# A change to a kernel

A Trainium2 kernel in Tile for eight cores. Each change is traced through the code before it is run; then its result is given, and at the end why.

## The inputs

From the reference program:

~~~python
D_MODEL = 1024
BATCH = 1
SEQ = 256
DEPTH = 1
CHUNK = 64
N_META = 16
META_PAD = CHUNK - N_META
ATTN_HEADS = 8
ATTN_KV_HEADS = 2
ATTN_GROUP = ATTN_HEADS // ATTN_KV_HEADS
ATTN_HEAD_DIM = 64
ATTN_WIDTH = ATTN_HEADS * ATTN_HEAD_DIM
KV_WIDTH = ATTN_KV_HEADS * ATTN_HEAD_DIM
WINDOW = 128
WINDOW_CHUNKS = WINDOW // CHUNK
N_PREV = WINDOW_CHUNKS - 1
RET_HEADS = 4
RET_HEAD_DIM = 128
RET_WIDTH = RET_HEADS * RET_HEAD_DIM
MIX_WIDTH = ATTN_WIDTH + RET_WIDTH
IN_WIDTH = ATTN_WIDTH + 2 * KV_WIDTH + 4 * RET_WIDTH
N_EXPERTS = 32
TOP_K = 4
D_FF = D_MODEL
SWIGLU_LIMIT = 7.0
SWIGLU_ALPHA = 1.702
NORM_EPS = 1e-5
NEG_INF = -1e30
kernel_name = "hybrid_swa_retention_moe_block"
_drawn_inputs = setup_float32
def setup_float32(seed: int = 0) -> dict:
    key = jax.random.key(0)
    ks = jax.random.split(key, 20)
    f32 = jnp.float32
    nrm = lambda k, shape, s: (jax.random.normal(k, shape, f32) * s)
    return {
        "x": nrm(ks[0], (BATCH, SEQ, D_MODEL), 1.0),
        "meta_tokens": nrm(ks[1], (N_META, D_MODEL), 1.0),
        "norm_mix_g": 1.0 + nrm(ks[2], (DEPTH, D_MODEL), 0.05),
        "w_in": nrm(ks[3], (DEPTH, D_MODEL, IN_WIDTH), D_MODEL ** -0.5),
        "q_norm_g": 1.0 + nrm(ks[4], (DEPTH, ATTN_HEAD_DIM), 0.05),
        "k_norm_g": 1.0 + nrm(ks[5], (DEPTH, ATTN_HEAD_DIM), 0.05),
        "attn_sinks": nrm(ks[6], (DEPTH, ATTN_HEADS), 0.5),
        "attn_out_g": 1.0 + nrm(ks[7], (DEPTH, ATTN_WIDTH), 0.05),
        "ret_norm_g": 1.0 + nrm(ks[8], (DEPTH, RET_WIDTH), 0.05),
        "w_out": nrm(ks[9], (DEPTH, MIX_WIDTH, D_MODEL), 0.5 * MIX_WIDTH ** -0.5),
        "norm_ffn_g": 1.0 + nrm(ks[10], (DEPTH, D_MODEL), 0.05),
        "router_w": nrm(ks[11], (DEPTH, D_MODEL, N_EXPERTS), D_MODEL ** -0.5),
        "router_b": nrm(ks[12], (DEPTH, N_EXPERTS), 0.01),
        "w_gate_up": nrm(ks[13], (DEPTH, N_EXPERTS, D_MODEL, 2 * D_FF), D_MODEL ** -0.5),
        "b_gate_up": nrm(ks[14], (DEPTH, N_EXPERTS, 2 * D_FF), 0.01),
        "w_down": nrm(ks[15], (DEPTH, N_EXPERTS, D_FF, D_MODEL), 0.5 * D_FF ** -0.5),
        "b_down": nrm(ks[16], (DEPTH, N_EXPERTS, D_MODEL), 0.01),
    }
def setup_float32(seed=0):
    import zlib
    import numpy as np
    out = dict(_drawn_inputs(seed))
    spreads = {}
    factors = {'attn_sinks': 64.0,
     'ret_norm_g': 3.329,
     'router_b': 11.629,
     'b_gate_up': 23.5,
     'b_down': 8.0,
     'q_norm_g': 2.968,
     'k_norm_g': 2.901,
     'attn_out_g': 2.759}
    for name, (base, spread) in spreads.items():
        noise = np.random.default_rng([zlib.crc32(name.encode()), seed]).standard_normal(out[name].shape)
        drawn = base * np.exp(spread * noise) if base else spread * noise
        out[name] = __import__('jax').numpy.asarray(drawn.astype(out[name].dtype))
    for name, factor in factors.items():
        out[name] = (out[name] * factor).astype(out[name].dtype)
    return out
def setup_inputs():
    return {k: jnp.asarray(v).astype(jnp.bfloat16) for k, v in setup_float32(0).items()}
~~~

## The kernel

This version passes the check below. Parts that the changes do not touch are left out, as marked.

~~~python
import numpy as np
import concourse.bass as bass
import concourse.tile as tile
from concourse import mybir
F32 = mybir.dt.float32
BF = mybir.dt.bfloat16
FH = mybir.dt.float16
ACT = mybir.ActivationFunctionType
ALU = mybir.AluOpType
AX = mybir.AxisListType
CORES = ("core_a", "core_b", "hbm")
GROUPS = [list(range(8))]
ET = mybir.EngineType
D = 1024
NM = 16
T = 256
NK = NM + T
C = 64
EPS = 1e-5
def input_shard_spec():
    return {
        "attn_sinks": (None, CORES),
        "attn_out_g": (None, CORES),
        "ret_norm_g": (None, ("core_a", "core_b")),
        "w_out": (None, None, CORES),
        "router_w": (None, CORES, None),
        "w_gate_up": (None, CORES, None, None),
        "b_gate_up": (None, CORES, None),
        "w_down": (None, CORES, None, None),
        "b_down": (None, CORES, None),
    }
def _table():
    tab = np.zeros((8, 128, 8), np.float32)
    p = np.arange(128)
    for c in range(8):
        h, half = c // 2, c % 2
        lg = np.log1p(-(2.0 ** (-5.0 - h)))
        ref = 128 * half
        tab[c, :, 0] = -(2.0 ** (-(c + 1)))
        tab[c, :, 1] = np.exp(lg * (ref - p)) * 128.0 ** -0.5
        tab[c, :, 2] = np.exp(lg * (ref - 128 - p)) * 128.0 ** -0.5 if half else 0.0
        tab[c, :NM, 3] = np.exp(lg * (ref + NM - p[:NM])) * 128.0 ** -0.5
        tab[c, :, 4] = np.exp(lg * p)
        tab[c, :, 5] = half
    return tab
def kernel(tc, ins, outs):
    nc = tc.nc
    tab_d = nc.inline_tensor(_table(), name="core_tab")
    out = outs[0]
    pid = nc.partition_id()
    head = pid // 2
    half = pid % 2
    kvh = pid // 4
    ds = bass.ds
    x = ins["x"]
    w_in = ins["w_in"]
    with tc.sbuf_pool(name="wts", bufs=24) as wp, tc.sbuf_pool(name="keep", bufs=1) as kp:
        identh = kp.tile([128, 128], FH, name="identh")
        identf = kp.tile([128, 128], F32, name="identf")
        ident = kp.tile([128, 128], BF, name="ident")
        ones = kp.tile([128, 128], BF, name="ones")
        tri = kp.tile([128, 128], BF, name="tri")
        iota = kp.tile([128, C], F32, name="iota")
        sel2 = kp.tile([2, 128], BF, name="sel2")
        mhalf = kp.tile([128, 8], F32, name="mhalf")
        xgT = kp.tile([128, 8, 4 * C], BF, name="xgT")
        ST = kp.tile([128, 2, 2, 128], BF, name="ST")
        combT = kp.tile([4, 2, 128], BF, name="combT")
        acc = kp.tile([128, 2, D], BF, name="acc")
        bgu = kp.tile([2, 2, 2 * D], BF, name="bgu")
        bdn = kp.tile([4, D], BF, name="bdn")
        gv = kp.tile([128, 32], F32, name="gv")
        wgu = {}
        wdn = {}
        with tc.sbuf_pool(name="pro", bufs=1) as pp, tc.psum_pool(name="pps", bufs=1) as ps:
            xs = pp.tile([128, 2, D], BF, name="xs")
            xm = pp.tile([NM, D], BF, name="xm")
            win = pp.tile([128, 8, 704], BF, name="win")
            vec = pp.tile([8, 128], BF, name="vec")
            vec2 = pp.tile([8, 128], BF, name="vec2")
            colq = pp.tile([64, 2], BF, name="colq")
            cola = pp.tile([64, 1], BF, name="cola")
            colr = pp.tile([128, 2], BF, name="colr")
            tab = pp.tile([128, 8], F32, name="tab")
            woR = pp.tile([128, 4, 128], BF, name="woR")
            woA = pp.tile([64, 8, 128], BF, name="woA")
            bias = pp.tile([128, 144 + NK], F32, name="bias")
            cmask = pp.tile([128, 2, 128], F32, name="cmask")
            rw = pp.tile([128, 32], BF, name="rw")
            rb = pp.tile([128, 32], BF, name="rb")
            snk = pp.tile([128, 1], BF, name="snk")
            order_all = tc.manual_schedule(engines={ET.PE, ET.Activation, ET.DVE, ET.Pool, ET.SP})
            order_all.__enter__()
            xv = x[0].rearrange("(b p) d -> p b d", p=128)
            wv = w_in[0].rearrange("(k p) c -> p k c", p=128)
            def load_in(o, w, s_):
                nc.sync.dma_start(out=win[:, :, o:o + w], in_=wv[:, :, ds(s_, w)])
            nc.sync.dma_start(out=xs[:, 0, :], in_=xv[:, 0, :])
            nc.sync.dma_start(out=vec[0:8, :], in_=ins["norm_mix_g"][0].rearrange("(k p) -> k p", p=128))
            nc.sync.dma_start(out=xs[:, 1, :], in_=xv[:, 1, :])
            nc.sync.dma_start(out=xm[:], in_=ins["meta_tokens"][:, :])
            load_in(64, 64, 512 + kvh * 64)
            load_in(0, 64, pid * 64)
            load_in(128, 64, 640 + kvh * 64)
            nc.sync.dma_start(out=tab[:], in_=tab_d[ds(pid, 1), :, :].rearrange("a p f -> p (a f)"))
            nc.sync.dma_start(out=colq[:, 0:1], in_=ins["q_norm_g"][0].unsqueeze(1))
            nc.sync.dma_start(out=colq[:, 1:2], in_=ins["k_norm_g"][0].unsqueeze(1))
            load_in(448, 128, 1280 + head * 128)
            load_in(576, 128, 768 + head * 128)
            nc.sync.dma_start(out=snk[:], in_=ins["attn_sinks"][0].partition_broadcast(128))
            load_in(192, 128, 1792 + head * 128)
            load_in(320, 128, 2304 + head * 128)
            nc.sync.dma_start(out=colr[:, 0:1], in_=ins["ret_norm_g"][0].unsqueeze(1))
            nc.sync.dma_start(out=cola[:], in_=ins["attn_out_g"][0].unsqueeze(1))
            nc.sync.dma_start(out=colr[:, 1:2], in_=ins["norm_ffn_g"][0, ds(pid * 128, 128)].unsqueeze(1))
            wo = ins["w_out"][0]
            nc.sync.dma_start(out=woR[:], in_=wo[512:1024, :].rearrange("(r p) c -> p r c", p=128))
            nc.sync.dma_start(out=woA[:], in_=wo[0:512, :].rearrange("(r p) c -> p r c", p=64))
            nc.sync.dma_start(out=vec2[:], in_=ins["norm_ffn_g"][0].rearrange("(k p) -> k p", p=128))
            nc.sync.dma_start(out=rw[:], in_=ins["router_w"][0])
            nc.sync.dma_start(out=rb[:], in_=ins["router_b"][0].partition_broadcast(128))
            nc.sync.dma_start(out=bgu[:], in_=ins["b_gate_up"][0].rearrange("(q e) f -> e q f", e=2))
            nc.sync.dma_start(out=bdn[:], in_=ins["b_down"][0])
            inflight = []
            def stream(**kw):
                d = nc.sync.dma_start(**kw)
                if len(inflight) >= 3:
                    tc.add_manual_dep(d.ins, inflight[-3].name, mybir.DependencyInfo(mybir.DependencyClass.Sync, mybir.DependencyReason.DATA), reason="stream")
                inflight.append(d.ins)
            for pr in range(2):
                es = (2 * pr, 2 * pr + 1)
                for k in range(8):
                    for e in es:
                        t = wp.tile([128, 2 * D], BF, name=f"wgu{e}_{k}", tag="w")
                        stream(out=t[:], in_=ins["w_gate_up"][0, e, k * 128:(k + 1) * 128, :])
                        wgu[e, k] = t
                for q in range(4):
                    for e in es:
                        wdn[e, q] = wp.tile([128, 8, 256], BF, name=f"wdn{e}_{q}", tag="w")
                    parts = ((0, 4), (4, 8)) if pr == 1 and q == 3 else ((0, 8),)
                    for k0, k1 in parts:
                        for e in es:
                            stream(out=wdn[e, q][:, k0:k1, :], in_=ins["w_down"][0, e, k0 * 128:k1 * 128, q * 256:(q + 1) * 256].rearrange("(k p) d -> p k d", p=128))
            mhalf0 = pp.tile([128, 1], F32, name="mhalf0")
            warm = pp.tile([128, 1], F32, name="warm")
            nc.vector.memset(mhalf0[:], 0.0)
            nc.scalar.activation(out=warm[:], in_=mhalf0[:], func=ACT.Exp)
            nc.gpsimd.memset(identh[:], 1.0)
            nc.gpsimd.affine_select(out=identh[:], in_=identh[:], pattern=[[-1, 128]], compare_op=ALU.is_equal, fill=0.0, base=0, channel_multiplier=1)
            nc.gpsimd.memset(mhalf[:], -0.5)
            nc.gpsimd.tensor_copy(out=ident[:], in_=identh[:])
            def rsqrt(dst, src, scale, n, p=128):
                tmp = pp.tile([p, n], F32, name="rs_tmp", tag="rs_tmp", bufs=4)
                nc.vector.tensor_scalar(out=tmp[:], in0=src, scalar1=scale, scalar2=EPS, op0=ALU.mult, op1=ALU.add)
                nc.gpsimd.tensor_tensor(out=dst, in0=tmp[:], in1=mhalf[0:p, 0:n], op=ALU.pow)
            xnT = pp.tile([128, 8, NK], FH, name="xnT")
            ss = pp.tile([128, 3], F32, name="ss")
            rstd = pp.tile([128, 3], F32, name="rstd")
            junk = pp.tile([128, D], BF, name="junk")
            jd = pp.tile([128, D], BF, name="jd")
            pv = ps.tile([128, 16], BF, name="pv", tag="B", bufs=2)
            xn = [pp.tile([128, D], FH, name=f"xn{i}") for i in range(3)]
            nc.scalar.activation(out=junk[:], in_=xs[:, 0, :], func=ACT.Square, accum_out=ss[:, 0:1])
            nc.scalar.activation(out=junk[0:NM, :], in_=xm[:], func=ACT.Square, accum_out=ss[0:NM, 2:3])
            nc.tensor.transpose(pv[:, 0:8], vec[:], ident[0:8, 0:8])
            nc.vector.scalar_tensor_tensor(out=jd[:], in0=xs[:, 1, :], scalar=1.0, in1=xs[:, 1, :], op0=ALU.mult, op1=ALU.mult, accum_out=ss[:, 1:2])
            rsqrt(rstd[:, 0:1], ss[:, 0:1], 1.0 / D, 1)
            nc.vector.tensor_copy(out=gv[:, 0:8], in_=pv[:, 0:8])
            rsqrt(rstd[:, 1:2], ss[:, 1:2], 1.0 / D, 1)
            nc.vector.tensor_scalar(out=xn[0][:], in0=xs[:, 0, :], scalar1=rstd[:, 0:1], scalar2=None, op0=ALU.mult)
            rsqrt(rstd[0:NM, 2:3], ss[0:NM, 2:3], 1.0 / D, 1, NM)
            nc.vector.tensor_scalar(out=xn[1][:], in0=xs[:, 1, :], scalar1=rstd[:, 1:2], scalar2=None, op0=ALU.mult)
            nc.vector.tensor_scalar(out=xn[2][0:NM, :], in0=xm[:], scalar1=rstd[0:NM, 2:3], scalar2=None, op0=ALU.mult)
            pt = [ps.tile([128, 8, 128], FH, name=f"pt{i}", tag="tp" if i < 2 else "A", bufs=2 if i < 2 else 4) for i in range(3)]
            for i, p in ((0, 128), (1, 128), (2, NM)):
                for k in range(8):
                    nc.tensor.transpose(pt[i][:, k, 0:p], xn[i][0:p, k * 128:(k + 1) * 128], identh[0:p, 0:p])
            for k in range(8):
                nc.scalar.activation(out=xnT[:, k, NM:NM + 128], in_=pt[0][:, k, :], func=ACT.Copy, scale=gv[:, k:k + 1])
            nc.vector.tensor_tensor(out=xnT[:, :, NM + 128:], in0=pt[1][:], in1=gv[:, 0:8].unsqueeze(2).to_broadcast([128, 8, 128]), op=ALU.mult)
            nc.vector.tensor_tensor(out=xnT[:, :, 0:NM], in0=pt[2][:, :, 0:NM], in1=gv[:, 0:8].unsqueeze(2).to_broadcast([128, 8, NM]), op=ALU.mult)
            nc.gpsimd.tensor_copy(out=identf[:], in_=identh[:])
            nc.gpsimd.iota(bias[:, 0:144], pattern=[[-1, 144]], base=NM, channel_multiplier=1, allow_small_or_imprecise_dtypes=True)
            nc.gpsimd.iota(bias[:, 144:], pattern=[[-1, NK]], base=NM + 128, channel_multiplier=1, allow_small_or_imprecise_dtypes=True)
            sq = pp.tile([128, 5, 64], F32, name="sq")
            nc.gpsimd.memset(sq[:, 2, :], 1.0)
            nc.gpsimd.memset(cmask[:], 1.0)
            nc.gpsimd.affine_select(out=cmask[:], in_=cmask[:], pattern=[[0, 2], [1, 128]], compare_op=ALU.is_ge, fill=0.0, base=0, channel_multiplier=-1)
            nc.vector.scalar_tensor_tensor(out=bias[:], in0=bias[:], scalar=-1.0, in1=bias[:], op0=ALU.mult, op1=ALU.max)
            qkg = pp.tile([64, 1], F32, name="qkg")
            nc.gpsimd.tensor_tensor(out=qkg[:], in0=colq[:, 0:1], in1=colq[:, 1:2], op=ALU.mult)
            nat = ps.tile([128, 2, 192], F32, name="nat", tag="A", bufs=4)
            natm = ps.tile([NM, 320], F32, name="natm", tag="A", bufs=4)
# ... lines 194 to 198 left out
            qn = pp.tile([128, 2, 64], F32, name="qn")
            qks = pp.tile([128, 5], F32, name="qks")
            qkr = pp.tile([128, 5], F32, name="qkr")
# ... lines 202 to 210 left out
            kn = pp.tile([128, 3, 64], F32, name="kn")
# ... lines 212 to 217 left out
            pk = ps.tile([128, NK], F32, name="pk", tag="B", bufs=2)
            pq = ps.tile([128, T], F32, name="pq", tag="B", bufs=2)
            krT = pp.tile([128, NK], FH, name="krT")
            qrT = pp.tile([128, 128], FH, name="qrT")
            qT = pp.tile([64, T], F32, name="qT")
            kT = pp.tile([64, NK], F32, name="kT")
            pqT = ps.tile([64, T], F32, name="pqT", tag="A", bufs=4)
            pkT = ps.tile([64, NK], F32, name="pkT", tag="A", bufs=4)
# ... lines 226 to 238 left out
            va = pp.tile([128, 3, 64], FH, name="va")
            snkf = pp.tile([128, 1], F32, name="snkf")
            nc.gpsimd.tensor_copy(out=snkf[:], in_=snk[:])
            nc.gpsimd.tensor_scalar(out=cmask[:, 0, :], in0=cmask[:, 0, :], scalar1=tab[:, 5:6], scalar2=None, op0=ALU.max)
            P = [None, None]
            l = pp.tile([128, 2], F32, name="l")
            pS = []
            for b in range(2):
                w = 144 if b == 0 else NK
                p_ = ps.tile([128, NK], F32, name="pS", tag="A", bufs=4)
                nc.tensor.matmul(p_[:, 0:w], lhsT=qT[:, b * 128:(b + 1) * 128], rhs=kT[:, 0:w], start=True, stop=True)
                pS.append(p_)
            pa = ps.tile([128, 3, 128], F32, name="pa", tag="tp", bufs=2)
# ... lines 252 to 254 left out
            nr = ps.tile([128, 2, 256], F32, name="nr", tag="B", bufs=2)
# ... lines 256 to 262 left out
            mx = pp.tile([128, 2], F32, name="mx")
            nm = pp.tile([128, 2], F32, name="nm")
            es_ = pp.tile([128, 2], F32, name="es")
            for b in range(2):
                w = 144 if b == 0 else NK
                sc = pp.tile([128, NK], F32, name="sc", tag="sc", bufs=2)
# ... lines 269 to 272 left out
                P[b] = pp.tile([128, NK], FH, name=f"P{b}")
# ... lines 274 to 276 left out
            at = pp.tile([128, 3, 128], BF, name="at")
# ... lines 278 to 280 left out
            vr = pp.tile([128, 3, 128], FH, name="vr")
            nc.scalar.copy(out=vr[:, 0:2, :], in_=nr[:, :, 0:128])
            nc.scalar.copy(out=vr[0:NM, 2, :], in_=natm[:, 192:320])
            pPT = ps.tile([128, 5, 128], FH, name="pPT", tag="tp", bufs=2)
# ... lines 285 to 288 left out
            pr_ = ps.tile([128, 128], F32, name="pr_", tag="B", bufs=2)
# ... lines 290 to 292 left out
            PT = pp.tile([128, 5, 128], FH, name="PT")
            nc.vector.tensor_copy(out=PT[:, 2:5, :], in_=pPT[:, 2:5, :])
            nc.scalar.copy(out=PT[0:NM, 0:2, :], in_=pPT[0:NM, 0:2, :])
            po = ps.tile([128, 2, 64], F32, name="po", tag="A", bufs=4)
# ... lines 297 to 301 left out
            grs = pp.tile([128, 128], F32, name="grs")
            th = pp.tile([128, 128], F32, name="th")
            nc.scalar.copy(out=grs[:], in_=gr)
            nc.scalar.activation(out=th[:], in_=grs[:], func=ACT.Tanh, scale=0.5)
            rsc = pp.tile([128, 128], F32, name="rsc")
            st = pp.tile([128, 6], F32, name="st")
            mv = pp.tile([128, 2], F32, name="mv")
            rr = pp.tile([128, 1], F32, name="rr")
# ... lines 310 to 313 left out
            rl = pp.tile([128, 2], F32, name="rl")
            nc.vector.tensor_tensor(out=l[:], in0=l[:], in1=es_[:], op=ALU.add)
            nc.vector.reciprocal(out=rl[:], in_=l[:])
            ao = pp.tile([128, 2, 64], F32, name="ao")
            nc.vector.tensor_tensor(out=ao[:], in0=po[:], in1=rl[:].unsqueeze(2).to_broadcast([128, 2, 64]), op=ALU.mult)
            sq2 = pp.tile([128, 2, 64], F32, name="sq2")
            as_ = pp.tile([128, 2], F32, name="as_")
            for b in range(2):
                nc.vector.scalar_tensor_tensor(out=sq2[:, b, :], in0=ao[:, b, :], scalar=1.0, in1=ao[:, b, :], op0=ALU.mult, op1=ALU.mult, accum_out=as_[:, b:b + 1])
            ar = pp.tile([128, 2], F32, name="ar")
            rsqrt(ar[:], as_[:], 1.0 / 64, 2)
            sg = pp.tile([128, 128], F32, name="sg")
            nc.vector.scalar_tensor_tensor(out=sg[:], in0=th[:], scalar=1.0, in1=grs[:], op0=ALU.add, op1=ALU.mult)
            rn = pp.tile([128, 128], F32, name="rn")
            nc.vector.scalar_tensor_tensor(out=rn[:], in0=rsc[:], scalar=mv[:, 0:1], in1=sg[:], op0=ALU.subtract, op1=ALU.mult)
            nc.vector.tensor_scalar(out=rn[:], in0=rn[:], scalar1=rr[:], scalar2=None, op0=ALU.mult)
            prT = ps.tile([128, 128], F32, name="prT", tag="B", bufs=2)
            nc.tensor.transpose(prT[:], rn[:], identf[:])
            gcol = pp.tile([128, 2], F32, name="gcol")
            nc.scalar.copy(out=gcol[:], in_=colr[:])
            acol = pp.tile([64, 1], F32, name="acol")
            nc.scalar.copy(out=acol[:], in_=cola[:])
            an = pp.tile([128, 2, 64], F32, name="an")
            nc.vector.tensor_tensor(out=an[:], in0=ao[:], in1=ar[:].unsqueeze(2).to_broadcast([128, 2, 64]), op=ALU.mult)
            rT = pp.tile([128, 128], FH, name="rT")
            nc.vector.tensor_scalar(out=rT[:], in0=prT[:], scalar1=gcol[:, 0:1], scalar2=0.5, op0=ALU.mult, op1=ALU.mult)
            paT = ps.tile([64, 2, 128], F32, name="paT", tag="A", bufs=4)
            for b in range(2):
                nc.tensor.transpose(paT[:, b, :], an[:, b, :], identf[:])
            aT = pp.tile([64, T], FH, name="aT")
# ... lines 344 to 349 left out
            t4 = pp.tile([128, 2, 8], F32, name="t4")
            nc.vector.memset(t4[:], 3.0e38)
            nc.vector.memset(acc[:], 0.0)
            xo = pp.tile([128, 2, 128], BF, name="xo")
            nc.vector.tensor_copy(out=xo[:], in_=xs[:, :, ds(pid * 128, 128)])
            gwr = pp.tile([128, 33], F32, name="gwr")
            nc.vector.tensor_scalar(out=gwr[:, 0:32], in0=rw[:], scalar1=gcol[:, 1:2], scalar2=None, op0=ALU.mult)
            nc.vector.memset(gwr[:, 32:33], 1.0)
            rbf = pp.tile([128, 32], F32, name="rbf")
            nc.vector.tensor_copy(out=rbf[:], in_=rb[:])
            pv2 = ps.tile([128, 16], BF, name="pv2", tag="B", bufs=2)
# ... lines 361 to 365 left out
            mixR = pp.tile([128, 8, 128], FH, name="mixR")
            mixA = pp.tile([64, 8, T], FH, name="mixA")
            with tc.collective(replica_groups=GROUPS, shared_outs=[mixR[:], mixA[:]], sems=2) as cc:
                i1 = cc.remote_dma_broadcast_einops(mixR[:], rT[:], remote_sem=cc.sems[0], repeat="R p f -> S p R f")
                i2 = cc.remote_dma_broadcast_einops(mixA[:], aT[:], remote_sem=cc.sems[1], repeat="R p f -> S p R f")
                cc.wait_inc(cc.sems[0], i1, acquire=[mixR[:]])
                cc.wait_inc(cc.sems[1], i2, acquire=[mixA[:]])
            phT = ps.tile([128, T], F32, name="phT", tag="A", bufs=4)
            phn = ps.tile([128, 2, 128], F32, name="phn", tag="A", bufs=4)
# ... lines 375 to 381 left out
            hT = pp.tile([128, T], F32, name="hT")
            nc.vector.tensor_copy(out=hT[:], in_=phT[:])
            hsq = pp.tile([128, T], F32, name="hsq")
            nc.scalar.activation(out=hsq[:], in_=phT[:], func=ACT.Square)
            pz = ps.tile([128, 2, 33], F32, name="pz", tag="B", bufs=2)
# ... lines 387 to 392 left out
            zp = pp.tile([128, 2, 33], F32, name="zp")
            nc.vector.tensor_copy(out=zp[:], in_=pz[:])
            hs = pp.tile([128, 2, 128], BF, name="hs")
            nc.scalar.copy(out=hs[:], in_=phn[:])
            nc.vector.tensor_copy(out=acc[:, :, ds(pid * 128, 128)], in_=hs[:])
            hall = pp.tile([128, 8, 2, 128], BF, name="hall")
            zall = pp.tile([128, 8, 66], F32, name="zall")
            with tc.collective(replica_groups=GROUPS, shared_outs=[hall[:], zall[:]], sems=2) as cc:
                i1 = cc.remote_dma_broadcast_einops(zall[:], zp[:].rearrange("p a b -> p (a b)"), remote_sem=cc.sems[0], repeat="R p f -> S p R f")
                i2 = cc.remote_dma_broadcast_einops(hall[:].rearrange("p r a b -> p r (a b)"), hs[:].rearrange("p a b -> p (a b)"), remote_sem=cc.sems[1], repeat="R p f -> S p R f")
                cc.wait_inc(cc.sems[0], i1, acquire=[zall[:]])
                cc.wait_inc(cc.sems[1], i2, acquire=[hall[:]])
            zs = pp.tile([128, 2, 33], F32, name="zs")
            nc.vector.tensor_reduce(out=zs[:].rearrange("p a b -> p (a b)"), in_=zall[:].rearrange("p r f -> p f r"), axis=AX.X, op=ALU.add)
            rs2 = pp.tile([128, 2], F32, name="rs2")
            rsqrt(rs2[:], zs[:, :, 32], 1.0 / D, 2)
            lg = pp.tile([128, 2, 32], F32, name="lg")
            top = pp.tile([128, 2, 8], F32, name="top")
            rep = pp.tile([128, 2, 32], F32, name="rep")
            nmx = pp.tile([128, 2], F32, name="nmx")
            ex = pp.tile([128, 2, 32], F32, name="ex")
# ... lines 414 to 421 left out
            msk = pp.tile([128, 2, 32], F32, name="msk")
            nc.vector.tensor_scalar(out=msk[:], in0=rep[:], scalar1=-2.0e38, scalar2=None, op0=ALU.is_le)
            nc.vector.tensor_tensor(out=ex[:], in0=ex[:], in1=msk[:], op=ALU.mult)
            sm = pp.tile([128, 2], F32, name="sm")
            nc.vector.tensor_reduce(out=sm[:], in_=ex[:], axis=AX.X, op=ALU.add)
            rsm = pp.tile([128, 2], F32, name="rsm")
            nc.vector.reciprocal(out=rsm[:], in_=sm[:])
            mo = pp.tile([128, 2, 4], BF, name="mo")
            go4 = pp.tile([128, 2, 4], F32, name="go4")
            gob = pp.tile([128, 2, 4], BF, name="gob")
# ... lines 432 to 434 left out
            pp_ = ps.tile([128, 2, 4], F32, name="ppos", tag="B", bufs=2)
# ... lines 436 to 438 left out
            pos = pp.tile([128, 2, 4], F32, name="pos")
            nc.vector.scalar_tensor_tensor(out=pos[:], in0=mo[:], scalar=-1024.0, in1=pp_[:], op0=ALU.mult, op1=ALU.add)
            nc.vector.tensor_scalar(out=pos[:], in0=pos[:], scalar1=1024.0, scalar2=None, op0=ALU.add)
            S = pp.tile([128, 8, C], BF, name="S")
            Sr = pp.tile([128, 2, 4 * C], BF, name="Sr")
            Sg = pp.tile([128, 8, C], BF, name="Sg")
# ... lines 445 to 447 left out
            for kk in range(4):
                pg = ps.tile([128, 2, 4 * C], F32, name="pg", tag="A", bufs=4)
# ... lines 450 to 453 left out
                for j in range(2):
                    k = 2 * kk + j
                    if j == 0:
                        nc.scalar.activation(out=xgT[:, k, :], in_=pg[:, j, :], func=ACT.Copy, scale=gv[:, 8 + k:9 + k])
                    else:
                        nc.vector.tensor_scalar(out=xgT[:, k, :], in0=pg[:, j, :], scalar1=gv[:, 8 + k:9 + k], scalar2=None, op0=ALU.mult)
            pst = ps.tile([128, 2, 2, 128], BF, name="pst", tag="tp", bufs=2)
            Sg4 = Sg[:].rearrange("p (b q e) c -> p b q (e c)", b=2, q=2)
            for q in range(2):
                for b in range(2):
                    nc.tensor.transpose(pst[:, q, b, :], Sg4[:, b, q, :], ident[:])
            nc.vector.tensor_copy(out=ST[:], in_=pst[:])
            pct = ps.tile([4, 2, 128], BF, name="pct", tag="tp", bufs=2)
            for b in range(2):
                nc.tensor.transpose(pct[:, b, :], gob[:, b, :], ident[:])
            nc.vector.tensor_copy(out=combT[:], in_=pct[:])
            order.__exit__(None, None, None)
        rcv = [kp.tile([128, 8, n], BF, name=f"rcv{i}") for i, n in enumerate((128, 64, 64))]
        red = [kp.tile([128, n], BF, name=f"red{i}") for i, n in enumerate((128, 64, 64))]
        full = [kp.tile([128, 8, n], BF, name=f"full{i}") for i, n in enumerate((128, 64, 64))]
        part = [kp.tile([128, 2, 4 * n], BF, name=f"part{i}") for i, n in enumerate((128, 64, 64))]
        with tc.sbuf_pool(name="ffn", bufs=2) as fp, tc.psum_pool(name="fps", bufs=1) as fs, \
                tc.collective(replica_groups=GROUPS, shared_outs=[t[:] for t in rcv + full], sems=6) as cc:
            Y = []
            inc = [0] * 6
            for pr in range(2):
                pgu = [fs.tile([128, 512], F32, name=f"pgu{n}", tag=f"g{n}") for n in range(4)]
                for n in range(4):
                    nc.tensor.matmul(pgu[n][:], lhsT=sel2[:], rhs=bgu[:, pr, n * 512:(n + 1) * 512], start=True, stop=False, skip_group_check=True)
                for k in range(8):
                    for n in range(4):
                        for j in range(2):
                            e = 2 * pr + j
                            nc.tensor.matmul(pgu[n][j * 64:(j + 1) * 64, :], lhsT=xgT[:, k, e * C:(e + 1) * C], rhs=wgu[e, k][:, n * 512:(n + 1) * 512], start=False, stop=(k == 7), skip_group_check=True)
                act = fp.tile([128, D], BF, name="act")
                for n in range(2):
                    g = fp.tile([128, 512], F32, name="g")
                    u = fp.tile([128, 512], F32, name="u")
                    sgm = fp.tile([128, 512], F32, name="sgm")
                    nc.vector.tensor_scalar(out=g[:], in0=pgu[n][:], scalar1=7.0, scalar2=None, op0=ALU.min)
                    nc.scalar.activation(out=sgm[:], in_=g[:], func=ACT.Tanh, scale=0.851)
                    nc.vector.tensor_scalar(out=u[:], in0=pgu[2 + n][:], scalar1=7.0, scalar2=-7.0, op0=ALU.min, op1=ALU.max)
                    nc.vector.scalar_tensor_tensor(out=u[:], in0=u[:], scalar=1.0, in1=g[:], op0=ALU.add, op1=ALU.mult)
                    nc.vector.scalar_tensor_tensor(out=act[:, n * 512:(n + 1) * 512], in0=sgm[:], scalar=1.0, in1=u[:], op0=ALU.add, op1=ALU.mult)
                pat = fs.tile([128, 8, 128], BF, name="pat", tag="pat")
                actT = fp.tile([128, 8, 128], BF, name="actT")
                for k in range(8):
                    nc.tensor.transpose(pat[:, k, :], act[:, k * 128:(k + 1) * 128], ident[:])
                    if k == 3:
                        nc.scalar.mul(out=actT[:, 0:4, :], in_=pat[:, 0:4, :], mul=0.5)
                nc.vector.tensor_scalar(out=actT[:, 4:8, :], in0=pat[:, 4:8, :], scalar1=0.5, scalar2=None, op0=ALU.mult)
                pc = []
                if pr == 1:
                    for q in range(4):
                        cs = slice(q * 256, (q + 1) * 256)
                        t = fs.tile([128, 2, 256], F32, name=f"pc{q}", tag=f"g{q}")
                        for b in range(2):
                            nc.tensor.matmul(t[:, b, :], lhsT=combT[:, b, :], rhs=bdn[:, cs], start=(b == 0), stop=False, skip_group_check=True)
                            nc.tensor.matmul(t[:, b, :], lhsT=ident[:], rhs=acc[:, b, cs], start=False, stop=False, skip_group_check=True)
                            nc.tensor.matmul(t[:, b, :], lhsT=ST[:, 0, b, :], rhs=Y[0][:, cs], start=False, stop=False, skip_group_check=True)
                        pc.append(t)
                pY = [fs.tile([128, 2, 256], F32, name=f"pY{n}", tag=f"y{n}") for n in range(2)]
                y = fp.tile([128, D], BF, name="y")
                Y.append(y)
                for q in range(4):
                    cs = slice(q * 256, (q + 1) * 256)
                    po_ = pY[q // 2][:, q % 2, :]
                    for k in range(8):
                        for j in range(2):
                            e = 2 * pr + j
                            nc.tensor.matmul(po_[j * 64:(j + 1) * 64, :], lhsT=actT[:, k, j * 64:(j + 1) * 64], rhs=wdn[e, q][:, k, :], start=(k == 0), stop=(k == 7), skip_group_check=True)
                    if pr == 0:
                        (nc.vector.tensor_copy if q % 2 else nc.scalar.copy)(out=y[:, cs], in_=po_)
                        continue
                    nc.vector.tensor_copy(out=y[:, q * 256:q * 256 + 128], in_=po_[:, 0:128])
                    nc.scalar.copy(out=y[:, q * 256 + 128:(q + 1) * 256], in_=po_[:, 128:256])
                    for b in range(2):
                        nc.tensor.matmul(pc[q][:, b, :], lhsT=ST[:, 1, b, :], rhs=y[:, cs], start=False, stop=True, skip_group_check=True)
                    pi = max(q - 1, 0)
                    po0 = 256 if q == 1 else 0
                    nc.vector.tensor_copy(out=part[pi][:, 0, po0:po0 + 256], in_=pc[q][:, 0, :])
                    nc.scalar.copy(out=part[pi][:, 1, po0:po0 + 256], in_=pc[q][:, 1, :])
                    if q == 0:
                        continue
                    inc[pi] = cc.remote_dma_broadcast_einops(rcv[pi][:], part[pi][:].rearrange("p b (s c) -> p (b s) c", s=4), remote_sem=cc.sems[pi], rearrange="R p S f -> S p R f")
            ov = out[0].rearrange("(b p) c -> p b c", p=128)
            c0 = 0
            for pi, n in enumerate((128, 64, 64)):
                cc.wait_inc(cc.sems[pi], inc[pi], acquire=[rcv[pi][:]])
                with nc.allow_low_precision("eight partial sums, rounded once"):
                    nc.vector.tensor_reduce(out=red[pi][:], in_=rcv[pi][:].rearrange("p r c -> p c r"), axis=AX.X, op=ALU.add)
                inc[3 + pi] = cc.remote_dma_broadcast_einops(full[pi][:], red[pi][:], remote_sem=cc.sems[3 + pi], repeat="R p f -> S p R f")
            for pi, n in enumerate((128, 64, 64)):
                cc.wait_inc(cc.sems[3 + pi], inc[3 + pi], acquire=[full[pi][:]])
                eng = (nc.scalar, nc.scalar, nc.sync)[pi]
                eng.dma_start(out=ov[:, :, c0:c0 + 4 * n], in_=full[pi][:].rearrange("p (b s) c -> p b (s c)", b=2))
                c0 += 4 * n
~~~

## The check

Each version is built for the chip and then run in the instruction-level simulator with its race detector on. The run must end, and the outputs must be finite and agree with the reference within bounds. A version can fail by a data race, a semaphore race, a deadlock, NaN or inf, wrong values, a read of memory that it has not written, or a refusal by the build. The simulator fills memory that was never written with NaN and refuses most reads of bytes that still belong to an earlier tile. Tile gives a tile its slot at its first write; tiles of one tag take their slots in the order in which the code first writes them, while other ready work may be reordered; a deadlock over slots is found when the kernel is built.

## Change 1, to the kernel above

~~~diff
--- before.py
+++ after.py
@@ -43,6 +43,11 @@
         tab[c, :, 4] = np.exp(lg * p)
         tab[c, :, 5] = half
     return tab
+def reduce_piece(cc, pi, inc, rcv, red, full, nc):
+    cc.wait_inc(cc.sems[pi], inc[pi], acquire=[rcv[pi][:]])
+    with nc.allow_low_precision("eight partial sums, rounded once"):
+        nc.vector.tensor_reduce(out=red[pi][:], in_=rcv[pi][:].rearrange("p r c -> p c r"), axis=AX.X, op=ALU.add)
+    inc[3 + pi] = cc.remote_dma_broadcast_einops(full[pi][:], red[pi][:], remote_sem=cc.sems[3 + pi], repeat="R p f -> S p R f")
 def kernel(tc, ins, outs):
     nc = tc.nc
     tab_d = nc.inline_tensor(_table(), name="core_tab")
@@ -54,7 +59,7 @@
     ds = bass.ds
     x = ins["x"]
     w_in = ins["w_in"]
-    with tc.sbuf_pool(name="wts", bufs=24) as wp, tc.sbuf_pool(name="keep", bufs=1) as kp:
+    with tc.sbuf_pool(name="wts", bufs=25) as wp, tc.sbuf_pool(name="keep", bufs=1) as kp:
         identh = kp.tile([128, 128], FH, name="identh")
         identf = kp.tile([128, 128], F32, name="identf")
         ident = kp.tile([128, 128], BF, name="ident")
@@ -67,7 +72,7 @@
         ST = kp.tile([128, 2, 2, 128], BF, name="ST")
         combT = kp.tile([4, 2, 128], BF, name="combT")
         acc = kp.tile([128, 2, D], BF, name="acc")
-        bgu = kp.tile([2, 2, 2 * D], BF, name="bgu")
+        bgu = kp.tile([2, 2, 4, 2, 256], BF, name="bgu")
         bdn = kp.tile([4, D], BF, name="bdn")
         gv = kp.tile([128, 32], F32, name="gv")
         wgu = {}
@@ -99,41 +104,49 @@
             nc.sync.dma_start(out=vec[0:8, :], in_=ins["norm_mix_g"][0].rearrange("(k p) -> k p", p=128))
             nc.sync.dma_start(out=xs[:, 1, :], in_=xv[:, 1, :])
             nc.sync.dma_start(out=xm[:], in_=ins["meta_tokens"][:, :])
+            nc.sync.dma_start(out=colq[:, 0:1], in_=ins["q_norm_g"][0].unsqueeze(1))
+            nc.sync.dma_start(out=colq[:, 1:2], in_=ins["k_norm_g"][0].unsqueeze(1))
             load_in(64, 64, 512 + kvh * 64)
             load_in(0, 64, pid * 64)
             load_in(128, 64, 640 + kvh * 64)
             nc.sync.dma_start(out=tab[:], in_=tab_d[ds(pid, 1), :, :].rearrange("a p f -> p (a f)"))
-            nc.sync.dma_start(out=colq[:, 0:1], in_=ins["q_norm_g"][0].unsqueeze(1))
-            nc.sync.dma_start(out=colq[:, 1:2], in_=ins["k_norm_g"][0].unsqueeze(1))
             load_in(448, 128, 1280 + head * 128)
             load_in(576, 128, 768 + head * 128)
             nc.sync.dma_start(out=snk[:], in_=ins["attn_sinks"][0].partition_broadcast(128))
             load_in(192, 128, 1792 + head * 128)
             load_in(320, 128, 2304 + head * 128)
-            nc.sync.dma_start(out=colr[:, 0:1], in_=ins["ret_norm_g"][0].unsqueeze(1))
-            nc.sync.dma_start(out=cola[:], in_=ins["attn_out_g"][0].unsqueeze(1))
-            nc.sync.dma_start(out=colr[:, 1:2], in_=ins["norm_ffn_g"][0, ds(pid * 128, 128)].unsqueeze(1))
             wo = ins["w_out"][0]
             nc.sync.dma_start(out=woR[:], in_=wo[512:1024, :].rearrange("(r p) c -> p r c", p=128))
             nc.sync.dma_start(out=woA[:], in_=wo[0:512, :].rearrange("(r p) c -> p r c", p=64))
-            nc.sync.dma_start(out=vec2[:], in_=ins["norm_ffn_g"][0].rearrange("(k p) -> k p", p=128))
-            nc.sync.dma_start(out=rw[:], in_=ins["router_w"][0])
-            nc.sync.dma_start(out=rb[:], in_=ins["router_b"][0].partition_broadcast(128))
-            nc.sync.dma_start(out=bgu[:], in_=ins["b_gate_up"][0].rearrange("(q e) f -> e q f", e=2))
-            nc.sync.dma_start(out=bdn[:], in_=ins["b_down"][0])
+            small = [
+                (colr[:, 0:1], ins["ret_norm_g"][0].unsqueeze(1)),
+                (cola[:], ins["attn_out_g"][0].unsqueeze(1)),
+                (colr[:, 1:2], ins["norm_ffn_g"][0, ds(pid * 128, 128)].unsqueeze(1)),
+                (vec2[:], ins["norm_ffn_g"][0].rearrange("(k p) -> k p", p=128)),
+                (rw[:], ins["router_w"][0]),
+                (rb[:], ins["router_b"][0].partition_broadcast(128)),
+                (bgu[:, 0], ins["b_gate_up"][0, 0:2].rearrange("e (g q c) -> e q g c", g=2, q=4)),
+                (bgu[:, 1], ins["b_gate_up"][0, 2:4].rearrange("e (g q c) -> e q g c", g=2, q=4)),
+                (bdn[:], ins["b_down"][0]),
+            ]
             inflight = []
             def stream(**kw):
                 d = nc.sync.dma_start(**kw)
                 if len(inflight) >= 3:
                     tc.add_manual_dep(d.ins, inflight[-3].name, mybir.DependencyInfo(mybir.DependencyClass.Sync, mybir.DependencyReason.DATA), reason="stream")
                 inflight.append(d.ins)
+                if len(inflight) > 1 and small:
+                    o_, i_ = small.pop(0)
+                    nc.sync.dma_start(out=o_, in_=i_)
             for pr in range(2):
                 es = (2 * pr, 2 * pr + 1)
-                for k in range(8):
-                    for e in es:
-                        t = wp.tile([128, 2 * D], BF, name=f"wgu{e}_{k}", tag="w")
-                        stream(out=t[:], in_=ins["w_gate_up"][0, e, k * 128:(k + 1) * 128, :])
-                        wgu[e, k] = t
+                for q in range(4):
+                    for k0 in (0, 4):
+                        for e in es:
+                            t = wp.tile([128, 4, 2, 256], BF, name=f"wgu{e}_{q}_{k0}", tag="w")
+                            src = ins["w_gate_up"][0, e, k0 * 128:(k0 + 4) * 128, :].rearrange("(k p) (g c) -> p k g c", p=128, g=2)
+                            stream(out=t[:], in_=src[:, :, :, q * 256:(q + 1) * 256])
+                            wgu[e, q, k0] = t
                 for q in range(4):
                     for e in es:
                         wdn[e, q] = wp.tile([128, 8, 256], BF, name=f"wdn{e}_{q}", tag="w")
@@ -468,6 +481,8 @@
                 nc.tensor.transpose(pct[:, b, :], gob[:, b, :], ident[:])
             nc.vector.tensor_copy(out=combT[:], in_=pct[:])
             order.__exit__(None, None, None)
+        order = tc.manual_schedule(engines={ET.PE, ET.Activation, ET.DVE})
+        order.__enter__()
         rcv = [kp.tile([128, 8, n], BF, name=f"rcv{i}") for i, n in enumerate((128, 64, 64))]
         red = [kp.tile([128, n], BF, name=f"red{i}") for i, n in enumerate((128, 64, 64))]
         full = [kp.tile([128, 8, n], BF, name=f"full{i}") for i, n in enumerate((128, 64, 64))]
@@ -476,57 +491,48 @@
                 tc.collective(replica_groups=GROUPS, shared_outs=[t[:] for t in rcv + full], sems=6) as cc:
             Y = []
             inc = [0] * 6
+            pc = []
             for pr in range(2):
-                pgu = [fs.tile([128, 512], F32, name=f"pgu{n}", tag=f"g{n}") for n in range(4)]
-                for n in range(4):
-                    nc.tensor.matmul(pgu[n][:], lhsT=sel2[:], rhs=bgu[:, pr, n * 512:(n + 1) * 512], start=True, stop=False, skip_group_check=True)
-                for k in range(8):
-                    for n in range(4):
+                actT = fp.tile([128, 8, 128], BF, name="actT")
+                pat = fs.tile([128, 8, 128], BF, name="pat", tag="pat")
+                acts = {}
+                def flip(q):
+                    for k in (2 * q, 2 * q + 1):
+                        nc.tensor.transpose(pat[:, k, :], acts[q][:, (k - 2 * q) * 128:(k - 2 * q + 1) * 128], ident[:])
+                    nc.scalar.mul(out=actT[:, 2 * q:2 * q + 2, :], in_=pat[:, 2 * q:2 * q + 2, :], mul=0.5)
+                for q in range(4):
+                    pgu = fs.tile([128, 2, 256], F32, name="pgu", tag="g", bufs=2)
+                    nc.tensor.matmul(pgu[:], lhsT=sel2[:], rhs=bgu[:, pr, q], start=True, stop=False, skip_group_check=True)
+                    for k in range(8):
                         for j in range(2):
                             e = 2 * pr + j
-                            nc.tensor.matmul(pgu[n][j * 64:(j + 1) * 64, :], lhsT=xgT[:, k, e * C:(e + 1) * C], rhs=wgu[e, k][:, n * 512:(n + 1) * 512], start=False, stop=(k == 7), skip_group_check=True)
-                act = fp.tile([128, D], BF, name="act")
-                for n in range(2):
-                    g = fp.tile([128, 512], F32, name="g")
-                    u = fp.tile([128, 512], F32, name="u")
-                    sgm = fp.tile([128, 512], F32, name="sgm")
-                    nc.vector.tensor_scalar(out=g[:], in0=pgu[n][:], scalar1=7.0, scalar2=None, op0=ALU.min)
+                            nc.tensor.matmul(pgu[j * 64:(j + 1) * 64], lhsT=xgT[:, k, e * C:(e + 1) * C], rhs=wgu[e, q, k // 4 * 4][:, k % 4], start=False, stop=(k == 7), skip_group_check=True)
+                    acts[q] = fp.tile([128, 256], BF, name="act")
+                    g = fp.tile([128, 256], F32, name="g")
+                    u = fp.tile([128, 256], F32, name="u")
+                    sgm = fp.tile([128, 256], F32, name="sgm")
+                    nc.vector.tensor_scalar(out=g[:], in0=pgu[:, 0, :], scalar1=7.0, scalar2=None, op0=ALU.min)
                     nc.scalar.activation(out=sgm[:], in_=g[:], func=ACT.Tanh, scale=0.851)
-                    nc.vector.tensor_scalar(out=u[:], in0=pgu[2 + n][:], scalar1=7.0, scalar2=-7.0, op0=ALU.min, op1=ALU.max)
+                    nc.vector.tensor_scalar(out=u[:], in0=pgu[:, 1, :], scalar1=7.0, scalar2=-7.0, op0=ALU.min, op1=ALU.max)
                     nc.vector.scalar_tensor_tensor(out=u[:], in0=u[:], scalar=1.0, in1=g[:], op0=ALU.add, op1=ALU.mult)
-                    nc.vector.scalar_tensor_tensor(out=act[:, n * 512:(n + 1) * 512], in0=sgm[:], scalar=1.0, in1=u[:], op0=ALU.add, op1=ALU.mult)
-                pat = fs.tile([128, 8, 128], BF, name="pat", tag="pat")
-                actT = fp.tile([128, 8, 128], BF, name="actT")
-                for k in range(8):
-                    nc.tensor.transpose(pat[:, k, :], act[:, k * 128:(k + 1) * 128], ident[:])
-                    if k == 3:
-                        nc.scalar.mul(out=actT[:, 0:4, :], in_=pat[:, 0:4, :], mul=0.5)
-                nc.vector.tensor_scalar(out=actT[:, 4:8, :], in0=pat[:, 4:8, :], scalar1=0.5, scalar2=None, op0=ALU.mult)
-                pc = []
-                if pr == 1:
-                    for q in range(4):
-                        cs = slice(q * 256, (q + 1) * 256)
-                        t = fs.tile([128, 2, 256], F32, name=f"pc{q}", tag=f"g{q}")
-                        for b in range(2):
-                            nc.tensor.matmul(t[:, b, :], lhsT=combT[:, b, :], rhs=bdn[:, cs], start=(b == 0), stop=False, skip_group_check=True)
-                            nc.tensor.matmul(t[:, b, :], lhsT=ident[:], rhs=acc[:, b, cs], start=False, stop=False, skip_group_check=True)
-                            nc.tensor.matmul(t[:, b, :], lhsT=ST[:, 0, b, :], rhs=Y[0][:, cs], start=False, stop=False, skip_group_check=True)
-                        pc.append(t)
-                pY = [fs.tile([128, 2, 256], F32, name=f"pY{n}", tag=f"y{n}") for n in range(2)]
+                    nc.vector.scalar_tensor_tensor(out=acts[q][:], in0=sgm[:], scalar=1.0, in1=u[:], op0=ALU.add, op1=ALU.mult)
+                    if q > 0:
+                        flip(q - 1)
+                flip(3)
                 y = fp.tile([128, D], BF, name="y")
                 Y.append(y)
+                pY = fs.tile([128, 2, 256], F32, name="pY", tag="y")
                 for q in range(4):
                     cs = slice(q * 256, (q + 1) * 256)
-                    po_ = pY[q // 2][:, q % 2, :]
+                    po_ = pY[:, q % 2, :]
                     for k in range(8):
                         for j in range(2):
                             e = 2 * pr + j
                             nc.tensor.matmul(po_[j * 64:(j + 1) * 64, :], lhsT=actT[:, k, j * 64:(j + 1) * 64], rhs=wdn[e, q][:, k, :], start=(k == 0), stop=(k == 7), skip_group_check=True)
-                    if pr == 0:
-                        (nc.vector.tensor_copy if q % 2 else nc.scalar.copy)(out=y[:, cs], in_=po_)
-                        continue
                     nc.vector.tensor_copy(out=y[:, q * 256:q * 256 + 128], in_=po_[:, 0:128])
                     nc.scalar.copy(out=y[:, q * 256 + 128:(q + 1) * 256], in_=po_[:, 128:256])
+                    if pr == 0:
+                        continue
                     for b in range(2):
                         nc.tensor.matmul(pc[q][:, b, :], lhsT=ST[:, 1, b, :], rhs=y[:, cs], start=False, stop=True, skip_group_check=True)
                     pi = max(q - 1, 0)
@@ -536,15 +542,24 @@
                     if q == 0:
                         continue
                     inc[pi] = cc.remote_dma_broadcast_einops(rcv[pi][:], part[pi][:].rearrange("p b (s c) -> p (b s) c", s=4), remote_sem=cc.sems[pi], rearrange="R p S f -> S p R f")
+                    if pi == 0:
+                        reduce_piece(cc, 0, inc, rcv, red, full, nc)
+                if pr == 0:
+                    for q in range(4):
+                        cs = slice(q * 256, (q + 1) * 256)
+                        t = fs.tile([128, 2, 256], F32, name=f"pc{q}", tag=f"c{q}")
+                        for b in range(2):
+                            nc.tensor.matmul(t[:, b, :], lhsT=combT[:, b, :], rhs=bdn[:, cs], start=(b == 0), stop=False, skip_group_check=True)
+                            nc.tensor.matmul(t[:, b, :], lhsT=ident[:], rhs=acc[:, b, cs], start=False, stop=False, skip_group_check=True)
+                            nc.tensor.matmul(t[:, b, :], lhsT=ST[:, 0, b, :], rhs=y[:, cs], start=False, stop=False, skip_group_check=True)
+                        pc.append(t)
             ov = out[0].rearrange("(b p) c -> p b c", p=128)
+            reduce_piece(cc, 1, inc, rcv, red, full, nc)
+            reduce_piece(cc, 2, inc, rcv, red, full, nc)
             c0 = 0
-            for pi, n in enumerate((128, 64, 64)):
-                cc.wait_inc(cc.sems[pi], inc[pi], acquire=[rcv[pi][:]])
-                with nc.allow_low_precision("eight partial sums, rounded once"):
-                    nc.vector.tensor_reduce(out=red[pi][:], in_=rcv[pi][:].rearrange("p r c -> p c r"), axis=AX.X, op=ALU.add)
-                inc[3 + pi] = cc.remote_dma_broadcast_einops(full[pi][:], red[pi][:], remote_sem=cc.sems[3 + pi], repeat="R p f -> S p R f")
             for pi, n in enumerate((128, 64, 64)):
                 cc.wait_inc(cc.sems[3 + pi], inc[3 + pi], acquire=[full[pi][:]])
                 eng = (nc.scalar, nc.scalar, nc.sync)[pi]
                 eng.dma_start(out=ov[:, :, c0:c0 + 4 * n], in_=full[pi][:].rearrange("p (b s) c -> p b (s c)", b=2))
                 c0 += 4 * n
+        order.__exit__(None, None, None)
~~~

### Trace

1. The hunks in order:
- `reduce_piece`: wait, reduce and broadcast of one piece, now a helper.
- `bufs=25` on pool `wts`: one more 4096-byte slot.
- `bgu` becomes `[2, 2, 4, 2, 256]`.
- `colq` loads move earlier; nine small loads move into `small`, issued inside `stream`.
- `wgu` is cut by column quarter and K half, keyed `[e, q, k0]`.
- A third `manual_schedule` covers the FFN on PE, ACT and DVE.
- `pgu` takes tag `g`, bufs 2; `pat` is filled by `flip`; `pY` becomes one tile; `pc` gets tags `c0` to `c3`.
- `reduce_piece(0)` runs inside the `q` loop of pair 1, pieces 1 and 2 after it.

2. Small loads. `small` pops when `len(inflight) > 1`, so streams 2 to 10 each issue one: nine entries, nine pops. Could a load sit behind a blocked stream? Slots first run out at stream 26, after the tenth. Readers such as `gcol` from `colr`, `rbf` from `rb` and the bias matmul from `bgu` are traced after the stream loops, so their dependencies exist. All nine destinations keep their names.

3. `bgu` contents. It holds 4096 elements, 8192 bytes, as before. `"e (g q c) -> e q g c"` with g=2, q=4 leaves c=256, since 2*4*256 = 2048. `bgu[:, 0]` takes experts 0:2 and `bgu[:, 1]` experts 2:4, equal to the old `(q e)` split. `bgu[:, pr, q]` is `[2, 2, 256]`: gate columns q*256 onward, then up columns.

4. Weights. The source `(k p) (g c) -> p k g c` has p=128, k=4, g=2, c=1024, then a 256-column slice. The tile is 4*2*256*2 = 4096 bytes, the size of a `wdn` tile. Trip q=0, k=0 reads `wgu[e, 0, 0][:, 0]`; k=5 reads `wgu[e, 0, 4][:, 1]`, which is row block 5; k=7 ends at block 7. Each moving operand has 512 columns, within the matmul limit.

5. Slots of tag `w`. Pair 0 writes 16 + 8 = 24 tiles; tile 25 is pair 1's first, and tile 26 needs a release. Can that release depend on a pair 1 tile? PE order is pair 0's gate and up, its down product, the `pc` seeds, and only then pair 1, so all 24 releases come from work that needs no later tile. Pair 1's remaining 23 tiles need 23 of those 24 releases. There is no cycle.

6. SBUF space. The weight pool is 25*4096 = 102400. Early `keep` tiles sum to 22176: 2080 of constants up to `mhalf`, `xgT` 4096, `ST` 1024, `combT` 512, `acc` 4096, `bgu` 8192, `bdn` 2048, `gv` 128. The `pro` tiles, padded to 32 bytes, sum to 76896, led by `win` 11264, `xn` 6144, `xnT` 4352, `xs`, `mixA` and `hall` 4096 each. That is 201472 while the prologue runs, against about 208 KiB. The `rcv`, `red`, `full` and `part` tiles add 4096+512+4096+4096 = 12800, making 214272, 1280 bytes over, if they are reserved together with `pro`. They are first written after the prologue block has closed, and a tile gets its slot at first write; on that rule they can take bytes `pro` gave back. In the FFN the `ffn` pool is smaller than `pro`. The space fits on the first-write rule, but this remains the narrowest place.

7. PSUM banks. `g` takes 2, `pat` 8*128*2 = 2048 bytes is 1, `y` is 1, and `c0` to `c3` are 4: eight of eight. `pgu` is 2*256*4 = 2048 bytes, one bank.

8. Accumulation in `pgu`. The bias matmul has `start=True` over 128 partitions and 512 columns, so it clears and sets the whole bank. The j=0 and j=1 matmuls then add on partitions 0:64 and 64:128, separate quadrants. At q=2 the slot of q=0 returns after its two DVE reads, both earlier in order than any DVE work that waits on q=2.

9. `pY` now serves four quarters in one bank. Does the `start` of q=1 harm q=0? By the Trainium skill's PSUM page, `first_mm` clears bits over the bank and written quadrants but not data, and q=0 is already complete. For q=2 in the same half as q=0, the reads into `y` must finish first; Tile tracks that write after read, as well as same-bank access between engines. The half is overwritten at k=0.

10. `pc` seeds stay open across pair 1. For b=0 `start=True` clears bank `c{q}`; b=1 finds clear bits in its columns and overwrites, then the others add. Pair 1 uses `g`, `pat` and `y`, none in those banks, so the bits and sums survive until `ST[:, 1, b, :]` adds. `y` is fully written for pair 0 before the seeds read it.

11. `flip`. PE order is q0, q1, flip(0), q2, flip(1), q3, flip(2), flip(3). flip(0) needs `acts[0]`, a DVE result from `pgu` q0. `acts[2]` reuses the slot of `acts[0]`, released by flip(0), ahead of q2's matmuls on PE. ACT runs tanh q0, tanh q1, then the copy for flip(0); the second tanh needs only DVE's `g`. For q=3 the transposes use blocks 6 and 7 with offsets 0 and 128. No engine waits on work behind its own wait.

12. Early reduction. At q=0 `part[0]` receives columns 0:256; at q=1 columns 256:512 and the broadcast follows. The DVE reduce then waits for all eight cores' pieces. Each core's send precedes that wait and needs no core's reduction, so no ring of waits forms. `inc[0]` exists at the call, `inc[1]` and `inc[2]` before the later calls. Sems 0 to 5 each still carry one broadcast, so no wait can be met by another increment. `red[0]` is written once and `full[0]` once.

13. Closing order. `order.__exit__` follows the pools and the collective. Output DMAs still wait through `acquire=[full[pi][:]]`. `allow_low_precision` still wraps the reduce.

14. Weighing. Layout, accumulation, slot order and collectives all close. The riskiest new access is pair 1's accumulation into `pc` opened in pair 0; it closes because `tag=f"c{q}"` gives those tiles their own banks. The remaining doubt is the 25th weight slot, over by 1280 bytes only if the late `keep` tiles are reserved alongside the prologue. The forecast is a pass, with a build refusal for space as the main alternative.

Verdict before the run: it passes the check (chance of passing: 62 in 100).

### Result

The version was refused by the build.

~~~text
ValueError: Not enough space for pool "pro" with 75.09375 kb per partition, max_allocated=0 in MemoryType.SB. There was 73.6875 kb per partition left
Pool allocated at kernel.py:96
~~~

## Trying a fix

Steps 6 and 14 named this place. The message's 75.09375 kb is step 6's 76896 bytes for "pro"; 73.6875 kb left is 75456, so 1440 are missing. The late `keep` tiles are therefore reserved alongside "pro". The added 4096-byte slot of `bufs=25` is the fault; 24 slots hold pair 0's 24 tiles.

~~~diff
--- before.py
+++ after.py
@@ -60,5 +60,5 @@
     x = ins["x"]
     w_in = ins["w_in"]
-    with tc.sbuf_pool(name="wts", bufs=25) as wp, tc.sbuf_pool(name="keep", bufs=1) as kp:
+    with tc.sbuf_pool(name="wts", bufs=24) as wp, tc.sbuf_pool(name="keep", bufs=1) as kp:
         identh = kp.tile([128, 128], FH, name="identh")
         identf = kp.tile([128, 128], F32, name="identf")
~~~

Returning 4096 bytes leaves 79552 for "pro", which needs 76896, so 2656 remain. Pair 1's first weight tile now waits for a release by pair 0's work, which needs no pair 1 tile; all nine small loads are issued by stream 10, before that wait. The main doubt is a fault the space refusal hid, such as the four-dimensional weight loads or the ordering of the new FFN schedule. Chance of passing: 76 in 100.

The patched version was refused by the build.

~~~text
ValueError: Unable to balance aps with more than 3 dims for APs wgu0_0_0_163 and w_gate_up with shapes [128, 8, 1, 256] and [128, 4, 2, 256]; aps [[2048, 128], [256, 8], [1, 1], [1, 256]] and [[2048, 128], [262144, 4], [1024, 2], [1, 256]]
Generated at kernel.py:134
ant_traceback:   File "test.py", line 546, in test_kernel
_ret = kernel(tc, ins, outs)
File "kernel.py", line 148, in kernel
stream(out=t[:], in_=src[:, :, :, q * 256:(q + 1) * 256])
File "kernel.py", line 134, in stream
d = nc.sync.dma_start(**kw)
I-164:  SP DMACopy wait:S[DMAHW1_88]>=32 out=[sym_ap(wgu0_0_0_163)] in=[sym_ap(w_gate_up)] queue=qSPDynamicHW mode=Copy oob_is_err=True cce_op=AluOpType.bypass single_packet=False ant_dge_precooked=False  update:S[DMAHW1_88]+=16 layer=timed_kernel
~~~

### A second try, on top of the first

The first fault is gone: the build passed the allocation of "pro" and now refuses a load that it hid. The weight source has four dims, [2048, 128], [262144, 4], [1024, 2] and [1, 256]; the gate and up halves lie 1024 elements apart, so they merge with neither K nor the 256 columns. The change's `stream(out=t[:], ...)` asks for all four in one DMA, over the limit of 3. A repair can give each DMA one half, leaving partition, K block and column; the tile layout can stay. The two new `bgu` loads have the same slip: their source steps are 2048 for e, 256 for q, 1024 for g and 1 for c, none mergeable in that order. They are split by half as well.

~~~diff
--- before.py
+++ after.py
@@ -126,6 +126,5 @@
                 (rw[:], ins["router_w"][0]),
                 (rb[:], ins["router_b"][0].partition_broadcast(128)),
-                (bgu[:, 0], ins["b_gate_up"][0, 0:2].rearrange("e (g q c) -> e q g c", g=2, q=4)),
-                (bgu[:, 1], ins["b_gate_up"][0, 2:4].rearrange("e (g q c) -> e q g c", g=2, q=4)),
+                *[(bgu[:, h, :, g, :], ins["b_gate_up"][0, 2 * h:2 * h + 2, g * D:(g + 1) * D].rearrange("e (q c) -> e q c", q=4)) for h in range(2) for g in range(2)],
                 (bdn[:], ins["b_down"][0]),
             ]
@@ -146,5 +145,6 @@
                             t = wp.tile([128, 4, 2, 256], BF, name=f"wgu{e}_{q}_{k0}", tag="w")
                             src = ins["w_gate_up"][0, e, k0 * 128:(k0 + 4) * 128, :].rearrange("(k p) (g c) -> p k g c", p=128, g=2)
-                            stream(out=t[:], in_=src[:, :, :, q * 256:(q + 1) * 256])
+                            for g in range(2):
+                                stream(out=t[:, :, g, :], in_=src[:, :, g, q * 256:(q + 1) * 256])
                             wgu[e, q, k0] = t
                 for q in range(4):
~~~

Each weight load now has dims of 128, 4 and 256, and each bias load 2, 4 and 256, so both balance in three. The two halves fill every tile. `small` holds eleven entries, popped by streams 2 to 12, within the first six weight tiles and long before slots run out. Space is unchanged. What remains is a further hidden fault, in the FFN schedule or the collectives. Chance of passing: 74 in 100.

The patched version passed the check.

The run confirms both repairs together for the check; the patched version was not run on a chip. No run tested the `bgu` split alone. The patch cures both faults. It gives up the 25th weight slot and sends each `wgu` tile as two loads. Because `stream` still waits on `inflight[-3]`, three loads in flight now cover one and a half such tiles. The printed code shows no other place to mend.

## Why change 1 failed

Two rules decide. First, the first message's figures fit only if a pool's space covers all its tiles, also those written after `pro` closes. From the Trainium skill's 208 KiB of usable SBUF per partition, `wts` and the space left give `keep` 35136 bytes; its printed tiles sum to 34976, and 160 bytes have no printed source. With 24 slots the earlier kernel had 2656 bytes to spare.

Second, as the second message states, the two sides of a DMA are balanced in at most 3 dims. Apart from the SBUF partition dim, dims whose steps run on from each other count as one. The earlier kernel kept to this: a `wgu` tile took whole 2048-column rows, `wdn` needed only partition, K block and column, and `bgu` was read in whole rows. Cutting column quarters out of both the gate and the up half adds a dim that merges with nothing.

On a chip. The build refuses this version, so no program exists and nothing reaches a chip.

The trace in hindsight. Step 6 went wrong first. Its sum for `pro` is exactly the message's request, and it saw the total go over once the late `keep` tiles were counted. It then set that sum aside with "a tile gets its slot at first write; on that rule they can take bytes `pro` gave back".

The slot rule concerns slots within a pool. That a pool's own space grows at first writes was assumed. The printed code pointed the other way: `keep` is one pool opened before `pro` and still open after it, with `rcv`, `red`, `full` and `part` as its tiles. The excess was 1440, not the 1280 of step 6. Step 14 named this refusal as the main alternative but ranked it below a pass.

Step 4 missed the second fault. It listed p, k, g and c with their sizes and checked bytes, row blocks and the matmul's width, but not how many dims one DMA may carry. Step 3 did the same with e, q, g and c for `bgu`. The early refusal for space hid this.

The deciding steps that hold are 5 for the weight slots, 7 for the banks, 8 to 10 for the accumulations, 11 for `flip` and 12 for the early reduction; the patched version leaves the code of steps 7 to 12 as it was and passed the check. Step 5's argument carries over to 24 slots, where tile 25 is the first that needs a release.

To carry over. When a change adds a slot to a pool or enlarges a tile in a kernel with little SBUF spare, add the slots of every tag of each pool open at the same time, including those of tiles first written after another pool has closed, and treat a total over the limit as a refusal. When it reshapes a load, merge the dims whose steps run on, the SBUF partition dim apart, and count those left on each side: more than 3 is a refusal too.
